# A change to a kernel

A Trainium2 kernel in raw Bass. Each change is traced through the code before it is run; then its result is given, and at the end why.

## The inputs

From the reference program:

~~~python
D_MODEL = 1024
BATCH = 1
SEQ = 512
DEPTH = 1
DEC_BATCH = 8
DEC_SEQ = 1
PAST_LEN = 2048
PAGE_SIZE = 128
N_Q_HEADS = 8
N_KV_HEADS = 2
Q_PER_KV = N_Q_HEADS // N_KV_HEADS
HEAD_DIM = 64
WINDOW = 128
Q_BLOCK = 128
N_BUCKETS = 32
MAX_DISTANCE = 128
N_DELTA_HEADS = 4
DK = 128
DV = 128
CONV_W = 4
CHUNK = 64
N_KEYS = 128
N_EXPERTS = N_KEYS * N_KEYS
PEER_HEADS = 8
PEER_KEY_DIM = 256
PEER_HALF = PEER_KEY_DIM // 2
PEER_TOPK = 16
PEER_BLOCK = 256
RMS_EPS = 1e-6
N_ADA = 6
ATTN_Q_W = N_Q_HEADS * HEAD_DIM
ATTN_KV_W = N_KV_HEADS * HEAD_DIM
DELTA_QK_W = N_DELTA_HEADS * DK
DELTA_V_W = N_DELTA_HEADS * DV
CONV_DIM = 2 * DELTA_QK_W + DELTA_V_W
IN_WIDTHS = (ATTN_Q_W, ATTN_KV_W, ATTN_KV_W, CONV_DIM, N_DELTA_HEADS, N_DELTA_HEADS, DELTA_V_W, D_MODEL, D_MODEL)
IN_W = sum(IN_WIDTHS)
kernel_name = 'hybrid_swa_gdn_peer_step'
~~~

The reference program's inputs, by name, type and shape:

~~~text
x_prompt: float32 [1, 512, 1024]
x_sample: float32 [8, 1, 1024]
cache_swa_k: float32 [1, 8, 128, 2, 64]
cache_swa_v: float32 [1, 8, 128, 2, 64]
state_conv: float32 [1, 8, 3, 1536]
state_delta: float32 [1, 8, 4, 128, 128]
c_prompt: float32 [1, 1024]
c_sample: float32 [8, 1024]
rel_bias: float32 [32, 8]
w_ada: float32 [1, 1024, 6144]
b_ada: float32 [1, 6144]
g_pre_mix: float32 [1, 1024]
g_post_mix: float32 [1, 1024]
g_pre_ffn: float32 [1, 1024]
g_post_ffn: float32 [1, 1024]
w_in: float32 [1, 1024, 4872]
attn_sinks: float32 [1, 8]
w_conv: float32 [1, 4, 1536]
a_log: float32 [1, 4]
dt_bias: float32 [1, 4]
delta_norm: float32 [1, 128]
w_att_out: float32 [1, 512, 1024]
w_delta_out: float32 [1, 512, 1024]
w_out: float32 [1, 1024, 1024]
w_query: float32 [1, 1024, 2048]
sub_keys: float32 [1, 2, 128, 128]
expert_u: float32 [1, 16384, 1024]
expert_v: float32 [1, 16384, 1024]
~~~

## The kernel

This version passes the check below. Parts that the changes do not touch are left out, as marked.

~~~python
from contextlib import ExitStack
from collections import namedtuple
import numpy as np
import concourse.bass as bass
from concourse import mybir
ALU = mybir.AluOpType
ACT = mybir.ActivationFunctionType
AX = mybir.AxisListType
F32 = mybir.dt.float32
U32 = mybir.dt.uint32
P = 128
D = 1024
KT = D // P
SEQ = 512
NT = SEQ // P
NB = 8
TOK = SEQ + NB
CUT = SEQ // 2
PARTS = ((0, CUT), (CUT, TOK))
HQ, HD = 8, 64
HG = 4
DH = 4
CT_N = 12
WIN = 128
NAT_W = 264
PH = 8
TOPK = 16
N_SEARCH = 27
NKEY = 128
SLOTS = 8
EPS = 1e-6
NEG = -1e30
B_ADA1, B_CONV, B_Q, B_Z, B_GA, B_GB, B_ADA2, B_BR, B_QRY = 16, 12, 4, 4, 8, 8, 32, 8, 16
BEHIND = [1] * B_CONV + [2] * B_Q + [1, 2] * 4
C_ID, C_LE, C_GT, C_ONE, C_LVL, C_IOTA, C_TK, C_KT = 0, 128, 256, 384, 512, 1408, 1424, 1432
C_W = 1560
K_BADA, K_GPM, K_GQM, K_GPF, K_GQF, K_CONV, K_DN, K_SINK, K_ALOG, K_DT, K_SINKS = 0, 48, 56, 64, 72, 80, 128, 129, 137, 141, 145
K_W = 146
class Steps:
    def __init__(self, eng, own):
        self.eng, self.own, self.n = eng, own, {}
    def __call__(self, ins, sem=None):
        sem = self.own if sem is None else sem
        ins.then_inc(sem, 1)
        self.n[sem.name] = self.n.get(sem.name, 0) + 1
        self.eng.wait_ge(sem, self.n[sem.name])
class Ring:
    def __init__(self, eng, banks, full, free):
        self.eng, self.banks, self.full, self.free, self.n = eng, banks, full, free, 0
    def to_fill(self):
        if self.n >= len(self.banks):
            self.eng.wait_ge(self.free, self.n - len(self.banks) + 1)
        self.n += 1
        return self.banks[(self.n - 1) % len(self.banks)]
    def to_read(self):
        self.eng.wait_ge(self.full, self.n + 1)
        self.n += 1
        return self.banks[(self.n - 1) % len(self.banks)]
def build(nc, I, O):
    with ExitStack() as ctx:
        def sb(name, shape, dt=F32):
            return ctx.enter_context(nc.sbuf_tensor(name, shape, dt))
        def sem(name):
            return ctx.enter_context(nc.semaphore(name))
        consts = sb("consts", [P, C_W])
        cols = sb("cols", [P, K_W])
        onehot = sb("onehot", [33, 384])
        relx = sb("relx", [33, HQ])
        rels = sb("rels", [33, NB * HQ])
        skt = sb("skt", [P, 2, NKEY])
        cT = sb("cT", [P, KT, 1 + NB])
        adaT = sb("adaT", [P, 6 * KT, 1 + NB])
        small = sb("small", [P, 360])
        zeros = sb("zeros", [P, P])
        bext = sb("bext", [HQ, 384])
# ... lines 76 to 78 left out
        ident, le, gt, ones = (consts[:, c:c + P] for c in (C_ID, C_LE, C_GT, C_ONE))
        X0, HT0, WB0, CT0, KV0, QT0, Z0, GA0, GB0, R0, E0 = (
            0, 5120, 9280, 13376, 19616, 23712, 25792, 27872, 32032, 36192, 44384)
        def at(lo, *shape):
            v = arena[:, lo:lo + int(np.prod(shape))]
            if len(shape) == 2:
                v = v.rearrange("p (a b) -> p a b", b=shape[1])
            if len(shape) == 3:
                v = v.rearrange("p (a b c) -> p a b c", b=shape[1], c=shape[2])
            return v
        x_t = at(X0, NT + 1, D)
        hT = at(HT0, KT, TOK)
        wplace = [at(WB0 + D * i, D) for i in range(4)] + [at(KV0 + D * i, D) for i in range(4)]
        ct = at(CT0, CT_N, TOK)
        qT = at(QT0, 4, TOK)
        zT = at(Z0, DH, TOK)
# ... lines 95 to 118 left out
        v_g1, v_a2, v_s2 = (at(R0 + D * i, D) for i in (0, 1, 2))
        s_g1, s_a2, s_s2 = (at(R0 + D * i, D) for i in (3, 4, 5))
        v_g2, s_g2 = at(R0 + 6144, D), at(R0 + 7168, D)
        t1, t2 = at(E0, D), at(E0 + D, D)
# ... lines 123 to 132 left out
            def __init__(self, lo, lo2, lo3):
                self.s_in, self.s_out = at(lo, 2, NKEY), at(lo + 256, 2, NKEY)
                self.sv, self.si = at(lo + 512, 2, TOPK), at(lo + 544, 2, TOPK).bitcast(U32)
                self.sif, self.pf, self.ee = at(lo + 576, 2, TOPK), at(lo + 608, 2, TOPK), at(lo + 640, 2, TOPK)
                self.pint = at(lo + 672, 2, TOPK).bitcast(U32)
                self.best, self.pos = at(lo + 704, TOPK), at(lo + 720, TOPK).bitcast(U32)
                self.gexp, self.ef = at(lo + 736, TOPK), at(lo + 752, TOPK)
                self.cand, self.cand2 = at(lo2, TOPK * TOPK), at(lo2 + 256, TOPK * TOPK)
                self.hit = at(lo2 + 512, 2, TOPK, TOPK)
                self.nbest, self.gsum = at(lo3, 1), at(lo3 + 1, 1)
# ... lines 143 to 146 left out
        def sm(lo, n):
            return small[:, lo:lo + n]
# ... lines 149 to 165 left out
        dbank = [ctx.enter_context(nc.psum_tensor(f"dbank{i}", [P, 512], F32)) for i in range(4)]
        abank = [ctx.enter_context(nc.psum_tensor(f"abank{i}", [P, 512], F32)) for i in range(2)]
        fsum = [[ctx.enter_context(nc.psum_tensor(f"fsum{i}", [P, 512], F32)) for i in range(2)], dbank[0:2]]
        names = """dring_full dring_free aring_full aring_free w_used consts_in cols_in cT_in x_in wnat_in bias_in
            cst_in keyc_in valc_in sdel_in wout_in xr_in skt_in silu_c ss_ready rms_ready rstd_ready xn_ready hT_ready
            conv_in conv_out silu_out sq_ready rn_ready l2_done nat_ready rels_ready qT_ready kT_ready ext_ready ext_out
            gx_ready beta_ready g_ready nm_ready exp_done prob_ready probT_ready att_done lt_ready kTs_ready
            ex_ready vb_ready mg_ready E_ready L_ready lm_ready a2_ready wt_ready S_ready r_ready vn_ready qs_ready
            o_ready orms_ready on_ready od_done sg_ready sa_ready sp_ready sn_ready vd_ready sd_ready merged_ready dg_ready
            ms_ready mr_ready h2_ready h2T_ready qry_ready h2sb_ready sc_ready best_ready gexp_ready topk_done
            sel_out sel_in gelu_ready w_ready diag_ready gc_ready f_read y_ready
            out_small out_k out_delta out_y dve_turn pool_turn dve_step act_step pool_step""".split()
        s = namedtuple("Semaphores", names)(*(sem(n) for n in names))
        w_full = [sem(f"w_full{i}") for i in range(8)]
        u_in = [sem(f"u_in{i}") for i in range(SLOTS)]
        v_in = [sem(f"v_in{i}") for i in range(SLOTS)]
        u_used = [sem(f"u_used{i}") for i in range(SLOTS)]
        v_used = [sem(f"v_used{i}") for i in range(SLOTS)]
        ROWS = [P] * NT + [NB]
        COL = [t * P for t in range(NT)] + [SEQ]
        def tcols(t):
            return slice(COL[t], COL[t] + ROWS[t])
        def searched(t, h):
            return h * (1 if t < NT - 1 else 2) + PH * t
        def next_heads(t, h):
            if isinstance(h, int) and h == PH - 1:
                return ([], [(t + 1, 0), (NT, 0)], [(t + 1, 0)])[(t < NT - 1) + (t < NT - 2)]
            return [(t, h + 1)] + [(NT, h + 1)] * (t == NT - 1)
        N_AHEAD = B_ADA1 + B_CONV + B_Q + B_Z + B_GA + B_GB + B_ADA2
        N_FIRST = N_AHEAD + B_BR + B_QRY
        PLACE = [n % 8 if n < N_AHEAD else n % 4 for n in range(N_FIRST)] + [2 + m % 2 for m in range(B_QRY)]
        def loads(n):
            return PLACE[:n + 1].count(PLACE[n])
        block = ctx.enter_context(nc.Block())
        @block.sync
        def _(sp):
            for n, place in enumerate(PLACE):
                if place in PLACE[:n]:
                    sp.wait_ge(s.w_used, n - PLACE[:n][::-1].index(place))
                if n == N_FIRST - B_QRY:
                    sp.wait_ge(s.sd_ready, 1)
                    sp.dma_start(wout, I["wout"]).then_inc(s.wout_in, 16)
                sp.dma_start(wplace[place], I["wstream"][n if n < N_FIRST else n - B_QRY]).then_inc(w_full[place], 16)
            for t in range(NT + 1):
                if t == NT - 1:
                    sp.wait_ge(s.topk_done, PH * (NT + 1))
                    for src, tmp in ((eidx, "sidx"), (gate, "sgate")):
                        sp.dma_start(I[tmp], src[0:NB, NT % 2, :]).then_inc(s.sel_out, 16)
                    sp.wait_ge(s.sel_out, 32)
                    for dst, tmp in ((sidx, "sidx"), (sgate, "sgate")):
                        for b in range(NB):
                            sp.dma_start(dst[b * TOPK:(b + 1) * TOPK, :],
                                           I[tmp][b, :].rearrange("(h k) -> k h", k=TOPK), allow_slow_non_contiguous=True).then_inc(s.sel_in, 16)
                sp.wait_ge(s.y_ready, t + 1)
                out = O["yp"][t * P:(t + 1) * P, :] if t < NT else O["ys"]
                sp.dma_start(out, x_t[0:ROWS[t], t, :]).then_inc(s.out_y, 16)
            sp.wait_ge(s.out_y, 16 * (NT + 1))
        @block.gpsimd
        def _(pool):
            step = Steps(pool, s.pool_step)
            pool.dma_start(cT[:, :, :], I["cT"]).then_inc(s.cT_in, 16)
            pool.dma_start(x_t[:, 0:NT, :], I["x"].rearrange("(t p) d -> p t d", p=P)).then_inc(s.x_in, 16)
            pool.dma_start(x_t[0:NB, NT, :], I["xs"]).then_inc(s.x_in, 16)
            pool.dma_start(consts[:, :], I["consts"]).then_inc(s.consts_in, 16)
            pool.dma_start(onehot[:, :], I["onehot"]).then_inc(s.consts_in, 16)
            pool.dma_start(cols[:, :], I["cols"]).then_inc(s.cols_in, 16)
            pool.dma_start(relx[0:32, :], I["rel"]).then_inc(s.cols_in, 16)
            pool.dma_start(cst, I["cst"]).then_inc(s.cst_in, 16)
            pool.wait_ge(s.hT_ready, 1)
            pool.dma_start(wnat, I["wnat"]).then_inc(s.wnat_in, 16)
            pool.dma_start(skt[:, :, :], I["skt"]).then_inc(s.skt_in, 16)
            pool.wait_ge(s.conv_out, CT_N)
            pool.dma_start(O["convp"], cpo[:, :, :]).then_inc(s.out_small, 16)
# ... lines 239 to 250 left out
            pool.wait_ge(s.l2_done, 2 * DH)
            pool.dma_start(bias, bass.AP(tensor=I["skew"].tensor, offset=P - 1,
                                         ap=[[383, P], [P * 384, HQ], [1, 256]])).then_inc(s.bias_in, 16)
            pool.wait_ge(s.hT_ready, KT + 1)
            pool.dma_start(sdel, I["sdel"]).then_inc(s.sdel_in, 16)
            pool.wait_ge(s.S_ready, NT + 1)
            pool.dma_start(O["deltap"], delta[:, :]).then_inc(s.out_delta, 16)
            pool.wait_ge(s.sd_ready, 1)
            pool.dma_start(O["deltas"], sdel).then_inc(s.out_delta, 16)
            pool.wait_ge(s.out_delta, 32)
            pool.dma_start(x_t[:, 0:NT, :], I["x"].rearrange("(t p) d -> p t d", p=P)).then_inc(s.xr_in, 16)
            pool.dma_start(x_t[0:NB, NT, :], I["xs"]).then_inc(s.xr_in, 16)
            pool.wait_ge(s.out_small, 64)
            def fetch(r, a, idx):
# ... lines 265 to 271 left out
                for j in range(SLOTS):
                    pool.indirect_dma_start(uring[j], None, I["eu"],
                                            bass.IndirectOffsetOnAxis(cur[:, a, j:j + 1], 0)).then_inc(u_in[j], 16)
                for j in range(SLOTS):
                    if later:
                        pool.wait_ge(v_used[j], r)
                        pool.sem_inc(s.pool_turn, 1)
                    pool.indirect_dma_start(vring[j], None, I["ev"],
                                            bass.IndirectOffsetOnAxis(cur[:, a, j:j + 1], 0)).then_inc(v_in[j], 16)
            pool.wait_ge(s.h2_ready, NT + 1)
            for t in range(NT):
                def head(h):
                    pool.wait_ge(s.topk_done, searched(t, h) + 1)
                    for a in range(2):
                        fetch(h * 2 + (2 * PH * t + a), a, eidx[:, t % 2, bass.ds(h * TOPK + a * SLOTS, SLOTS)])
# ... lines 287 to 293 left out
        def _(act):
            step = Steps(act, s.act_step)
            ring = Ring(act, abank, s.aring_full, s.aring_free)
            A = act.activation
            def empty(dst, cols_from=slice(0, 512), rows=slice(0, P), func=ACT.Copy, **kw):
                b = ring.to_read()
                src = b[rows, cols_from]
                if len(dst.shape) == 3:
                    src = src.rearrange("p (a q) -> p a q", q=dst.shape[2])
                step(A(dst, src, func, **kw), s.aring_free)
# ... lines 304 to 338 left out
            def gates(n):
                for m in range(gate_at[0], gate_at[0] + n):
                    dst = zT[:, m, :] if m < B_Z else (gaT[:, m - B_Z, :] if m < B_Z + B_GA else gbT[:, m - B_Z - B_GA, :])
                    for lo, hi in PARTS:
                        empty(dst[:, lo:hi], slice(0, hi - lo), func=ACT.Silu if m < B_Z else ACT.Sigmoid)
                gate_at[0] += n
# ... lines 345 to 406 left out
            def norm(i):
                t = i // 2 if i < 2 * (NT + 1) else i - 2 * (NT + 1)
                r = slice(0, ROWS[t])
                act.wait_ge(s.ms_ready, i + 1)
                step(A(rstd[r, 0:1], ssx[r, 0:1], ACT.Sqrt, bias=eps[r, :], scale=1.0 / D), s.mr_ready)
            def transposed(t):
                for g in range(2):
                    empty(h2T[t // 2][:, 4 * g:4 * g + 4, (t % 2) * P:(t % 2 + 1) * P])
            def scores(n):
                rows = ROWS[n]
                if n >= 2:
                    act.wait_ge(s.topk_done, PH * (n - 1))
                for g in range(4):
                    empty(sc[n % 2][0:rows, g * 512:(g + 1) * 512], rows=slice(0, rows))
                act.sem_inc(s.sc_ready, 1)
            def best_exp(count, jobs):
                for i, (n, h) in enumerate(jobs):
                    r, lane = slice(0, ROWS[n]), lanes[i]
                    act.wait_ge(s.best_ready, count + (i + 1))
                    A(lane.gexp[r, :], lane.best[r, :], ACT.Exp, bias=lane.nbest[r, :],
                      accum_out=lane.gsum[r, :]).then_inc(s.gexp_ready, 1)
# ... lines 428 to 446 left out
            def query(h, a):
                act.wait_ge(s.aring_full, h * 2 + (late + a + 1))
                A(qryT[1][:, bass.ds(h * 2 + a, 1), :], late_banks[a][:, 0:TOK - CUT].unsqueeze(1), ACT.Copy).then_inc(s.aring_free, 1)
            def weigh(r, a, base):
                act.wait_ge(u_used[SLOTS - 1], r + 1)
                A(act8[:, a, :], act8[:, a, :], ACT.Gelu).then_inc(s.gelu_ready, 1)
                act.wait_ge(s.w_ready, r + 1)
                for j in range(SLOTS):
                    if not (isinstance(r, int) and r == 0):
                        act.wait_ge(v_used[j], r)
                    A(diag[:, j, 0:base.shape[1]], base, ACT.Copy, scale=w8[:, a, j:j + 1]).then_inc(s.diag_ready, 1)
# ... lines 458 to 460 left out
                def head(h):
                    weigh(h * 2 + 2 * PH * t, 0, ident)
                    if t == 0:
                        query(h, 0)
                    if next_heads(t, h):
                        best_exp(searched(t, h) + (1 if t < NT - 1 else 2), next_heads(t, h))
                    if t and isinstance(h, int) and h == 0:
                        norm(2 * (NT + 1) + t - 1)
                    weigh(h * 2 + (2 * PH * t + 1), 1, ident)
                    if t == 0:
                        query(h, 1)
# ... lines 472 to 486 left out
        def _(pe):
            dring = Ring(pe, dbank, s.dring_full, s.dring_free)
            aring = Ring(pe, abank, s.aring_full, s.aring_free)
            stream = [0]
            def mm(out, lhsT, rhs, first=True, last=True):
                return pe.matmul(out, lhsT, rhs, start=first, stop=last)
            def weights():
                n = stream[0]
                pe.wait_ge(w_full[PLACE[n]], 16 * loads(n))
                stream[0] += 1
                return wplace[PLACE[n]].rearrange("p (k m) -> p k m", m=P)
            def block_before_used(ins):
                if stream[0] > 1:
                    ins.then_inc(s.w_used, 1)
            def project(x, parts=PARTS):
                w = weights()
                for i, (lo, hi) in enumerate(parts):
                    b = aring.to_fill()
                    for k in range(KT):
                        last = mm(b[:, 0:hi - lo], w[:, k, :], x[:, k, lo:hi], k == 0, k == KT - 1)
                        if i == 0 and k == 0:
                            block_before_used(last)
                    last.then_inc(s.aring_full, 1)
            mod_at, mod_bank = [0], [None]
            def modulation(blocks):
                for _ in range(blocks):
                    j = mod_at[0] % KT
                    mod_at[0] += 1
                    if j == 0:
                        mod_bank[0] = dring.to_fill()
                    w = weights()
                    for k in range(KT):
                        last = mm(mod_bank[0][:, 9 * j:9 * j + 9], w[:, k, :], cT[:, k, :], k == 0, k == KT - 1)
                        if k == 0:
                            block_before_used(last)
                    if j == KT - 1:
                        last.then_inc(s.dring_full, 1)
            pe.wait_ge(s.silu_c, 1)
            modulation(B_ADA1)
            pe.wait_ge(s.consts_in, 32)
            pe.wait_ge(s.xn_ready, NT + 1)
            for k in range(KT):
                b = dring.to_fill()
                for t in range(NT):
                    last = pe.transpose(b[:, t * P:(t + 1) * P], x_t[:, t, k * P:(k + 1) * P], ident)
                last.then_inc(s.dring_full, 1)
            b = dring.to_fill()
            for k in range(KT):
                last = pe.transpose(b[:, k * NB:(k + 1) * NB], x_t[0:NB, NT, k * P:(k + 1) * P], consts[0:NB, 0:NB])
            last.then_inc(s.dring_full, 1)
            pe.wait_ge(s.hT_ready, KT + 1)
            for m in range(CT_N):
                project(hT)
# ... lines 540 to 555 left out
            b = aring.to_fill()
            mm(b[0:HQ, 0:384], relx[:, :], onehot[:, :]).then_inc(s.aring_full, 1)
            for m in range(2 * DH):
                pe.wait_ge(s.sq_ready, m + 1)
# ... lines 560 to 674 left out
                def per_head(ring, full, left, right):
                    b = ring.to_fill()
                    for h in range(DH):
                        last = mm(b[:, h * P:(h + 1) * P], left(h), right[:, h * P:(h + 1) * P])
                    last.then_inc(full, 1)
# ... lines 680 to 707 left out
            for h in range(DH):
                last = pe.transpose(b[0:NB, h * P:(h + 1) * P], sdv[12][:, h * NB:(h + 1) * NB], ident)
            last.then_inc(s.dring_full, 1)
            pe.wait_ge(s.sn_ready, 1)
            b = dring.to_fill()
            for h in range(DH):
                last = pe.transpose(b[0:NB, h * P:(h + 1) * P], sdv[8][:, h * NB:(h + 1) * NB], ident)
            last.then_inc(s.dring_full, 1)
            pe.wait_ge(s.sn_ready, 2)
            b = aring.to_fill()
            mm(b[:, 0:32], ones, sdv[10]).then_inc(s.aring_full, 1)
            for h in range(DH):
                pe.wait_ge(s.vd_ready, h + 1)
                for g in range(2):
                    b = dring.to_fill()
                    mm(b[:, :], kn8[:, h * P:(h + 1) * P], at(R0 + 1024 * (h % 2), 1024)[0:NB, g * 512:(g + 1) * 512]).then_inc(s.dring_full, 1)
            pe.wait_ge(s.att_done, 1)
            pe.wait_ge(s.od_done, NT + 1)
            for m in range(B_BR):
                w = weights()
                for lo, hi in PARTS:
                    for k0, x in ((0, attT), (4, odT)):
                        b = dring.to_fill()
                        for k in range(4):
                            last = mm(b[:, 0:hi - lo], w[:, k0 + k, :], x[:, k, lo:hi], k == 0, k == 3)
                            if lo == 0 and k0 == 0 and k == 0:
                                block_before_used(last)
                        last.then_inc(s.dring_full, 1)
            for i, v in enumerate((2, 4, 3, 5)):
                pe.wait_ge(s.dg_ready, i + 1)
                for g in range(2):
                    b = dring.to_fill()
                    mm(b[:, :], ones, t1[:, g * 512:(g + 1) * 512]).then_inc(s.dring_full, 1)
                for g in range(2):
                    b = dring.to_fill()
                    for j in range(4):
                        last = pe.transpose(b[0:NB, j * P:(j + 1) * P], adaT[:, v * KT + 4 * g + j, 1:9], ident)
                    last.then_inc(s.dring_full, 1)
            def mix(t):
                for g in range(2):
                    b = dring.to_fill()
                    for k in range(KT):
                        last = mm(b[0:ROWS[t], :], gaT[:, k, tcols(t)], wout[:, k, g * 512:(g + 1) * 512], k == 0, k == KT - 1)
                    last.then_inc(s.dring_full, 1)
            def transposed(t):
                pe.wait_ge(s.h2_ready, t + 1)
                for g in range(2):
                    b = aring.to_fill()
                    for j in range(4):
                        last = pe.transpose(b[:, j * P:(j + 1) * P], h2[:, t, (4 * g + j) * P:(4 * g + j + 1) * P], ident)
                    last.then_inc(s.aring_full, 1)
            def scores(n):
                part, lo = (n // 2, (n % 2) * P) if n < NT else (1, SEQ - CUT)
                for g in range(4):
                    b = aring.to_fill()
                    for e in range(4):
                        m = 4 * g + e
                        last = mm(b[0:ROWS[n], e * P:(e + 1) * P], qryT[part][:, m, lo:lo + ROWS[n]], skt[:, m % 2, :])
                    last.then_inc(s.aring_full, 1)
            pe.wait_ge(s.merged_ready, KT)
            pe.wait_ge(s.wout_in, 16)
            for t in range(NT + 1):
# ... lines 770 to 791 left out
            def query(h, a):
                w = wplace[2 + a].rearrange("p (k m) -> p k m", m=P)
                pe.wait_ge(w_full[2 + a], h * 16 + 16 * loads(N_FIRST + a))
                pe.wait_ge(s.aring_free, h * 2 + (late + a - 1))
                for k in range(KT):
                    last = mm(late_banks[a][:, 0:TOK - CUT], w[:, k, :], h2T[1][:, k, :], k == 0, k == KT - 1)
                    if k == 0:
                        block_before_used(last)
                last.then_inc(s.aring_full, 1)
            def clear(n):
                if n == 1:
                    pe.wait_ge(s.dring_free, dring.n)
                if n >= 2:
                    pe.wait_ge(s.f_read, n - 1)
                for g in range(2):
                    pe.matmul(fsum[n % 2][g][:, :], zeros[:, :], consts[:, 0:512], start=True, stop=False, skip_group_check=True)
            def add_round(n, r, cols_):
                for j in range(SLOTS):
                    pe.wait_ge(s.diag_ready, r * SLOTS + (j + 1))
                    pe.wait_ge(v_in[j], r * 16 + 16)
                    for g in range(2):
                        last = pe.matmul(fsum[n % 2][g][0:cols_, :], diag[:, j, 0:cols_], vring[j][:, g * 512:(g + 1) * 512],
                                         start=False, stop=False, skip_group_check=True)
                    last.then_inc(v_used[j], 1)
# ... lines 816 to 821 left out
                def head(h):
                    for a in range(2):
                        if t == 0:
                            query(h, a)
                        add_round(t, h * 2 + (2 * PH * t + a), P)
# ... lines 827 to 836 left out
        def _(dve):
            step = Steps(dve, s.dve_step)
            ring = Ring(dve, dbank, s.dring_full, s.dring_free)
            TT, TS, STT, TTR = dve.tensor_tensor, dve.tensor_scalar, dve.scalar_tensor_tensor, dve.tensor_tensor_reduce
            copy, recip = dve.tensor_copy, dve.reciprocal
            def bc(v, axis, n):
                shape = list(v.shape)
                shape.insert(axis, n)
                return v.unsqueeze(axis).to_broadcast(shape)
            def three(v, q=P):
                return v.rearrange("p (a q) -> p a q", q=q)
            step(dve.memset(ubuf, 0.0))
# ... lines 849 to 857 left out
            for t in range(NT + 1):
                dve.wait_ge(s.rms_ready, t + 1)
                step(recip(rstd[0:ROWS[t], t:t + 1], rstd[0:ROWS[t], t:t + 1]), s.rstd_ready)
            def modulation(v):
                a = adaT[:, v * KT:(v + 1) * KT, :]
                b = ring.to_read()
                step(TT(a, b[:, 0:72].rearrange("p (k c) -> p k c", c=9),
                        bc(cols[:, K_BADA + v * KT:K_BADA + (v + 1) * KT], 2, 9), ALU.add), s.dring_free)
                gain = {1: K_GPM, 2: K_GQM, 4: K_GPF, 5: K_GQF}.get(v)
                if gain is not None:
                    step(STT(a, a, 1.0 if v in (1, 4) else 0.0, bc(cols[:, gain:gain + KT], 2, 9), ALU.add, ALU.mult))
            dve.wait_ge(s.cols_in, 32)
            modulation(0)
            modulation(1)
            for k in range(KT):
                b = ring.to_read()
                step(TS(hT[:, k, 0:SEQ], b[:, :], adaT[:, KT + k, 0:1], adaT[:, k, 0:1], ALU.mult, ALU.add), s.dring_free)
                dve.sem_inc(s.hT_ready, 1)
            b = ring.to_read()
            step(TT(hT[:, :, SEQ:TOK], three(b[:, 0:KT * NB], NB), adaT[:, KT:2 * KT, 1:9], ALU.mult), s.dring_free)
            step(TT(hT[:, :, SEQ:TOK], hT[:, :, SEQ:TOK], adaT[:, 0:KT, 1:9], ALU.add), s.hT_ready)
            step(copy(rels[:, :].rearrange("p (b h) -> p b h", h=HQ), bc(relx[:, :], 1, NB)), s.rels_ready)
            dve.wait_ge(s.cst_in, 16)
            for m in range(CT_N):
                dve.wait_ge(s.conv_in, m + 1)
                u = ubuf[:, m % 2, :]
                us = u[:, 515:547].rearrange("p (b i) -> p b i", i=4)
                step(copy(us[:, :, 0:3], cst[:, m, :, :]))
# ... lines 886 to 893 left out
                            step(STT(out, src, w, out, ALU.mult, ALU.add))
                        else:
                            step(STT(out, src, w, out, ALU.mult, ALU.add), s.conv_out)
            for m in range(2 * DH + 1):
                if m < 2 * DH:
                    dve.wait_ge(s.silu_out, m + 1)
                    step(TT(sqb[:, m % 2, :], ct[:, m, :], ct[:, m, :], ALU.mult), s.sq_ready)
                if m >= 1:
                    dve.wait_ge(s.rn_ready, m)
                    r = rnb[:, (m - 1) % 2, :]
                    step(recip(r, r))
                    step(TT(ct[:, m - 1, :], ct[:, m - 1, :], r, ALU.mult), s.l2_done)
            for v in range(2, 6):
                modulation(v)
            dve.wait_ge(s.nat_ready, NT + 1)
            step(TT(gtmp, nat[:, :, 256:260], bc(cols[:, K_DT:K_DT + 4], 1, NT + 1), ALU.add), s.gx_ready)
            dve.wait_ge(s.beta_ready, 1)
# ... lines 911 to 959 left out
            def spread(ch):
                step(TT(three(mgt[:, ch % 2, :]), bc(gt, 1, DH), bc(gg[:, ch, :], 2, P), ALU.mult), s.mg_ready)
# ... lines 962 to 1045 left out
            dve.sem_inc(s.sd_ready, 1)
            dve.wait_ge(s.sa_ready, 2)
            step(recip(rr, rr))
            step(TT(oo, oo, rr, ALU.mult))
# ... lines 1050 to 1055 left out
                        step(TT(v, v, b[:, 0:hi - lo], ALU.mult), s.dring_free)
                step(TT(gaT[:, m, :], gaT[:, m, :], gbT[:, m, :], ALU.add), s.merged_ready)
            dve.wait_ge(s.out_small, 64)
            for v, vp_, vs_ in ((2, v_g1, s_g1), (4, v_a2, s_a2), (3, v_s2, s_s2), (5, v_g2, s_g2)):
                step(TT(three(t1), bc(ident, 1, KT), bc(adaT[:, v * KT:(v + 1) * KT, 0], 2, P), ALU.mult), s.dg_ready)
                for dst, r in ((vp_, P), (vs_, NB)):
                    for g in range(2):
                        b = ring.to_read()
                        step(copy(dst[0:r, g * 512:(g + 1) * 512], b[0:r, :]), s.dring_free)
            def mean_square(src, r, k):
                step(TTR(t2[r, :], src, src, 1.0, 0.0, ALU.mult, ALU.add, ssx[r, 0:1]), s.ms_ready)
                dve.wait_ge(s.mr_ready, k)
                step(recip(rstd[r, 0:1], rstd[r, 0:1]))
# ... lines 1069 to 1082 left out
            def search(jobs, count, base):
# ... lines 1084 to 1086 left out
                def after(*keys, bare=False):
                    dve.wait_ge(s.dve_step, base + max(last.get(k, 0) for k in keys))
                    if bare and looped:
                        dve.sem_inc(s.dve_turn, 1)
                def did(key, ins):
                    ins.then_inc(s.dve_step, 1)
                    steps_done[0] += 1
                    last[key] = steps_done[0]
# ... lines 1095 to 1110 left out
                H = [(i, n, slice(0, ROWS[n]), h, lanes[i]) for i, (n, h) in enumerate(jobs)]
# ... lines 1112 to 1154 left out
            def dots(r, a, x, g):
                for j in range(SLOTS):
                    dve.wait_ge(u_in[j], r * 16 + 16)
                    TTR(uring[j], uring[j], x, 1.0, 0.0, ALU.mult, ALU.add, act8[:, a, j:j + 1]).then_inc(u_used[j], 1)
                dve.wait_ge(s.gelu_ready, r + 1)
                TT(w8[:, a, :], act8[:, a, :], g, ALU.mult).then_inc(s.w_ready, 1)
            steps = [0]
            def next_step(ins):
                ins.then_inc(s.dve_step, 1)
                steps[0] += 1
                dve.wait_ge(s.dve_step, steps[0])
            def finish(t, g2):
                r = slice(0, ROWS[t])
                dve.wait_ge(v_used[SLOTS - 1], 2 * PH * (t + 1) if t < NT else 2 * PH * NT + 1)
                next_step(copy(t1[r, 0:512], fsum[t % 2][0][r, :]))
                step(copy(t1[r, 512:1024], fsum[t % 2][1][r, :]), s.f_read)
                step(TTR(t2[r, :], t1[r, :], t1[r, :], 1.0, 0.0, ALU.mult, ALU.add, ssx[r, 0:1]), s.ms_ready)
                dve.wait_ge(s.mr_ready, 2 * (NT + 1) + t + 1)
                next_step(recip(rstd[r, 0:1], rstd[r, 0:1]))
                next_step(STT(t1[r, :], t1[r, :], rstd[r, 0:1], g2[r, :], ALU.mult, ALU.mult))
                step(TT(x_t[r, t, :], x_t[r, t, :], t1[r, :], ALU.add), s.y_ready)
# ... lines 1176 to 1183 left out
            for t in range(NT):
                lanes_in_use = 1 + (t == NT - 1)
                def head(h, base):
                    for a in range(2):
                        r = h * 2 + (2 * PH * t + a)
                        if not (isinstance(r, int) and r == 0):
                            dve.wait_ge(s.w_ready, r)
                        copy(gcur[:, :], gate[:, t % 2, bass.ds(h * TOPK + a * SLOTS, SLOTS)]).then_inc(s.gc_ready, 1)
                        dve.wait_ge(s.gc_ready, r + 1)
                        dots(r, a, h2[:, t, :], gcur[:, :])
# ... lines 1194 to 1212 left out
def layout(a):
    f = lambda v: np.ascontiguousarray(v, dtype=np.float32)
    blocks = lambda w: w.reshape(KT, P, -1, P).transpose(2, 1, 0, 3)
    w_in, w_ada = a["w_in"][0], a["w_ada"][0]
    aq, ak, av, conv, dec, bb, z, g_a, g_b = np.split(w_in, np.cumsum([512, 128, 128, 1536, 4, 4, 512, 1024]), axis=1)
    pair = [h * HD + i for g in range(HG) for h in (g, g + HG) for i in range(HD)]
    ada = blocks(w_ada)
    branch = np.concatenate([a["w_att_out"][0][pair], a["w_delta_out"][0]], axis=0)
    ahead = np.concatenate([blocks(conv), blocks(aq[:, pair]), blocks(z), blocks(g_a), blocks(g_b)])
    order, later = [], iter(ada[B_ADA1:])
    for i, block in enumerate(ahead):
        order += [block] + [next(later) for _ in range(BEHIND[i] if i < len(BEHIND) else 0)]
    wstream = np.concatenate([ada[:B_ADA1], np.stack(order), blocks(branch), blocks(a["w_query"][0])], axis=0)
    tile = lambda v: v.reshape(-1, P).T
    cols = np.concatenate(
        [tile(a["b_ada"][0]), tile(a["g_pre_mix"][0]), tile(a["g_post_mix"][0]), tile(a["g_pre_ffn"][0]), tile(a["g_post_ffn"][0]),
         a["w_conv"][0].reshape(4, CT_N, P).transpose(2, 1, 0).reshape(P, -1), tile(a["delta_norm"][0]),
         np.broadcast_to(a["attn_sinks"][0], (P, 8)), np.broadcast_to(a["a_log"][0], (P, 4)), np.broadcast_to(a["dt_bias"][0], (P, 4)),
         np.tile(a["attn_sinks"][0], 16)[:, None]], axis=1)
    c = np.concatenate([a["c_prompt"], a["c_sample"]], axis=0)
    return {
        "cT": f(c.T.reshape(KT, P, 1 + NB).transpose(1, 0, 2)),
        "x": f(a["x_prompt"][0]), "xs": f(a["x_sample"][:, 0]),
        "wstream": f(wstream), "wnat": f(np.concatenate([ak, av, dec, bb], axis=1).reshape(KT, P, NAT_W).transpose(1, 0, 2)),
        "wout": f(a["w_out"][0].reshape(KT, P, D).transpose(1, 0, 2)),
        "cols": f(cols), "rel": f(a["rel_bias"]),
        "cst": f(a["state_conv"][0].reshape(NB, 3, CT_N, P).transpose(3, 2, 0, 1)),
        "kc": f(a["cache_swa_k"][0].reshape(NB, WIN, P)), "vc": f(a["cache_swa_v"][0].reshape(NB, WIN, P)),
        "sdel": f(a["state_delta"][0].transpose(2, 1, 0, 3)),
        "skt": f(a["sub_keys"][0].transpose(2, 0, 1)),
        "eu": f(a["expert_u"][0]), "ev": f(a["expert_v"][0]),
    }
def constants():
    r, c = np.arange(P)[:, None], np.arange(P)[None, :]
    out = [r == c, r <= c, r > c, np.ones((P, P))]
    for lv in range(7):
        m = 1 << lv
        out.append((r // (2 * m) == c // (2 * m)) & (r % (2 * m) >= m) & (c % (2 * m) < m))
    out.append(np.broadcast_to(np.arange(TOPK), (P, TOPK)))
    out.append(r // TOPK == c[:, 0:NB])
    out.append((c // TOPK == r) & (r < NB))
    onehot = np.zeros((33, 384), np.float32)
    for i in range(384):
        d = 255 - i
        if 0 <= d < WIN:
            big = 16 + int(np.log(np.float32(max(d, 1)) / np.float32(16)) / np.float32(np.log(8.0)) * np.float32(16))
            onehot[d if d < 16 else min(big, 31), i] = 1.0
        else:
            onehot[32, i] = 1.0
    return {"consts": np.concatenate([np.asarray(o, np.float32) for o in out], axis=1), "onehot": onehot}
OUTS = {"yp": (SEQ, D), "ys": (NB, D), "kp": (WIN, P), "vp": (WIN, P), "convp": (P, CT_N, 3), "deltap": (P, 512),
        "ks": (NB, WIN, P), "vs": (NB, WIN, P), "convs": (P, CT_N, NB, 3), "deltas": (P, DH, NB, P)}
def kernel(**inputs):
# ... lines 1266 to 1269 left out
    arrays.update(constants())
    ins = {k: nc.dram_tensor("in_" + k, v.shape, F32, kind="ExternalInput").ap() for k, v in arrays.items()}
    ins["skew"] = nc.dram_tensor("skew", (HQ, P, 384), F32, kind="Internal").ap()
    ins["sidx"] = nc.dram_tensor("sidx", (NB, P), U32, kind="Internal").ap()
    ins["sgate"] = nc.dram_tensor("sgate", (NB, P), F32, kind="Internal").ap()
    outs = {k: nc.dram_tensor("out_" + k, v, F32, kind="ExternalOutput").ap() for k, v in OUTS.items()}
    build(nc, ins, outs)
# ... lines 1277 to 1286 left out
~~~

## The check

Each version is built for the chip and then run in the instruction-level simulator with its race detector on. The run must end, and the outputs must be finite and agree with the reference within bounds. A version can fail by a data race, a semaphore race, a deadlock, NaN or inf, wrong values, a read of memory that it has not written, or a refusal by the build. The simulator fills memory that was never written with NaN and refuses most reads of bytes that still belong to an earlier tile.

## Change 1, to the kernel above

~~~diff
--- before.py
+++ after.py
@@ -34,8 +34,10 @@
 BEHIND = [1] * B_CONV + [2] * B_Q + [1, 2] * 4
 C_ID, C_LE, C_GT, C_ONE, C_LVL, C_IOTA, C_TK, C_KT = 0, 128, 256, 384, 512, 1408, 1424, 1432
 C_W = 1560
-K_BADA, K_GPM, K_GQM, K_GPF, K_GQF, K_CONV, K_DN, K_SINK, K_ALOG, K_DT, K_SINKS = 0, 48, 56, 64, 72, 80, 128, 129, 137, 141, 145
-K_W = 146
+K_CONV, K_DN, K_SINK, K_ALOG, K_DT, K_SINKS = 0, 48, 49, 57, 61, 65
+K_W = 66
+NCOND = 1 + NB
+CHUNK = 4
 class Steps:
     def __init__(self, eng, own):
         self.eng, self.own, self.n = eng, own, {}
@@ -68,8 +70,8 @@
         relx = sb("relx", [33, HQ])
         rels = sb("rels", [33, NB * HQ])
         skt = sb("skt", [P, 2, NKEY])
-        cT = sb("cT", [P, KT, 1 + NB])
-        adaT = sb("adaT", [P, 6 * KT, 1 + NB])
+        cT = sb("cT", [P, KT, NCOND])
+        adaT = sb("adaT", [P, 2 * KT, NCOND])
         small = sb("small", [P, 360])
         zeros = sb("zeros", [P, P])
         bext = sb("bext", [HQ, 384])
@@ -88,7 +90,9 @@
             return v
         x_t = at(X0, NT + 1, D)
         hT = at(HT0, KT, TOK)
-        wplace = [at(WB0 + D * i, D) for i in range(4)] + [at(KV0 + D * i, D) for i in range(4)]
+        wplace = [at(WB0 + D * i, D) for i in range(4)]
+        brow1, brow2 = at(GA0 + 2 * D, 2 * D)[0:NCOND], at(GB0, 4 * D)[0:NCOND]
+        grow, mrow1, mrow2 = at(KV0, 4 * D)[0:NCOND], at(Z0, 2 * D)[0:NCOND], at(X0, 4 * D)[0:NCOND]
         ct = at(CT0, CT_N, TOK)
         qT = at(QT0, 4, TOK)
         zT = at(Z0, DH, TOK)
@@ -171,12 +175,12 @@
             conv_in conv_out silu_out sq_ready rn_ready l2_done nat_ready rels_ready qT_ready kT_ready ext_ready ext_out
             gx_ready beta_ready g_ready nm_ready exp_done prob_ready probT_ready att_done lt_ready kTs_ready
             ex_ready vb_ready mg_ready E_ready L_ready lm_ready a2_ready wt_ready S_ready r_ready vn_ready qs_ready
-            o_ready orms_ready on_ready od_done sg_ready sa_ready sp_ready sn_ready vd_ready sd_ready merged_ready dg_ready
+            o_ready orms_ready on_ready od_done sg_ready sa_ready sp_ready sn_ready vd_ready sd_ready merged_ready rows_in brow_in mrow_ready mrows_ready mod_out mod_in
             ms_ready mr_ready h2_ready h2T_ready qry_ready h2sb_ready sc_ready best_ready gexp_ready topk_done
             sel_out sel_in gelu_ready w_ready diag_ready gc_ready f_read y_ready
             out_small out_k out_delta out_y dve_turn pool_turn dve_step act_step pool_step""".split()
         s = namedtuple("Semaphores", names)(*(sem(n) for n in names))
-        w_full = [sem(f"w_full{i}") for i in range(8)]
+        w_full = [sem(f"w_full{i}") for i in range(4)]
         u_in = [sem(f"u_in{i}") for i in range(SLOTS)]
         v_in = [sem(f"v_in{i}") for i in range(SLOTS)]
         u_used = [sem(f"u_used{i}") for i in range(SLOTS)]
@@ -191,9 +195,8 @@
             if isinstance(h, int) and h == PH - 1:
                 return ([], [(t + 1, 0), (NT, 0)], [(t + 1, 0)])[(t < NT - 1) + (t < NT - 2)]
             return [(t, h + 1)] + [(NT, h + 1)] * (t == NT - 1)
-        N_AHEAD = B_ADA1 + B_CONV + B_Q + B_Z + B_GA + B_GB + B_ADA2
-        N_FIRST = N_AHEAD + B_BR + B_QRY
-        PLACE = [n % 8 if n < N_AHEAD else n % 4 for n in range(N_FIRST)] + [2 + m % 2 for m in range(B_QRY)]
+        N_FIRST = B_ADA1 + B_CONV + B_Q + B_Z + B_GA + B_GB + B_ADA2 + B_BR + B_QRY
+        PLACE = [n % 4 for n in range(N_FIRST)] + [2 + m % 2 for m in range(B_QRY)]
         def loads(n):
             return PLACE[:n + 1].count(PLACE[n])
         block = ctx.enter_context(nc.Block())
@@ -223,15 +226,20 @@
         @block.gpsimd
         def _(pool):
             step = Steps(pool, s.pool_step)
+            def row(lo, n):
+                return bass.AP(tensor=I["rows"].tensor, offset=lo, ap=[[0, NCOND], [1, n]])
             pool.dma_start(cT[:, :, :], I["cT"]).then_inc(s.cT_in, 16)
             pool.dma_start(x_t[:, 0:NT, :], I["x"].rearrange("(t p) d -> p t d", p=P)).then_inc(s.x_in, 16)
             pool.dma_start(x_t[0:NB, NT, :], I["xs"]).then_inc(s.x_in, 16)
             pool.dma_start(consts[:, :], I["consts"]).then_inc(s.consts_in, 16)
+            pool.dma_start(brow1, row(0, 2 * D)).then_inc(s.rows_in, 16)
+            pool.dma_start(grow, row(6 * D, 4 * D)).then_inc(s.rows_in, 16)
             pool.dma_start(onehot[:, :], I["onehot"]).then_inc(s.consts_in, 16)
             pool.dma_start(cols[:, :], I["cols"]).then_inc(s.cols_in, 16)
             pool.dma_start(relx[0:32, :], I["rel"]).then_inc(s.cols_in, 16)
             pool.dma_start(cst, I["cst"]).then_inc(s.cst_in, 16)
             pool.wait_ge(s.hT_ready, 1)
+            pool.dma_start(brow2, row(2 * D, 4 * D)).then_inc(s.brow_in, 16)
             pool.dma_start(wnat, I["wnat"]).then_inc(s.wnat_in, 16)
             pool.dma_start(skt[:, :, :], I["skt"]).then_inc(s.skt_in, 16)
             pool.wait_ge(s.conv_out, CT_N)
@@ -251,12 +259,17 @@
             pool.wait_ge(s.l2_done, 2 * DH)
             pool.dma_start(bias, bass.AP(tensor=I["skew"].tensor, offset=P - 1,
                                          ap=[[383, P], [P * 384, HQ], [1, 256]])).then_inc(s.bias_in, 16)
-            pool.wait_ge(s.hT_ready, KT + 1)
+            pool.wait_ge(s.mrows_ready, 8)
+            pool.dma_start(I["mod"], mrow2).then_inc(s.mod_out, 16)
+            pool.wait_ge(s.mod_out, 16)
             pool.dma_start(sdel, I["sdel"]).then_inc(s.sdel_in, 16)
             pool.wait_ge(s.S_ready, NT + 1)
             pool.dma_start(O["deltap"], delta[:, :]).then_inc(s.out_delta, 16)
             pool.wait_ge(s.sd_ready, 1)
             pool.dma_start(O["deltas"], sdel).then_inc(s.out_delta, 16)
+            for i, (v, vs_) in enumerate(((v_g1, s_g1), (v_s2, s_s2), (v_a2, s_a2), (v_g2, s_g2))):
+                pool.dma_start(v, bass.AP(tensor=I["mod"].tensor, offset=i * D, ap=[[0, P], [1, D]])).then_inc(s.mod_in, 16)
+                pool.dma_start(vs_[0:NB, :], I["mod"][1:NCOND, i * D:(i + 1) * D]).then_inc(s.mod_in, 16)
             pool.wait_ge(s.out_delta, 32)
             pool.dma_start(x_t[:, 0:NT, :], I["x"].rearrange("(t p) d -> p t d", p=P)).then_inc(s.xr_in, 16)
             pool.dma_start(x_t[0:NB, NT, :], I["xs"]).then_inc(s.xr_in, 16)
@@ -510,20 +523,26 @@
             mod_at, mod_bank = [0], [None]
             def modulation(blocks):
                 for _ in range(blocks):
-                    j = mod_at[0] % KT
+                    q = mod_at[0] % CHUNK
                     mod_at[0] += 1
-                    if j == 0:
+                    if q == 0:
                         mod_bank[0] = dring.to_fill()
-                    w = weights()
-                    for k in range(KT):
-                        last = mm(mod_bank[0][:, 9 * j:9 * j + 9], w[:, k, :], cT[:, k, :], k == 0, k == KT - 1)
-                        if k == 0:
+                    w = weights().rearrange("p k m -> p (k m)")
+                    for e in range(2):
+                        last = mm(mod_bank[0][0:NCOND, :], cT[:, 2 * q + e, :], w[:, e * 512:(e + 1) * 512],
+                                  q == 0 and e == 0, q == CHUNK - 1 and e == 1)
+                        if e == 0:
                             block_before_used(last)
-                    if j == KT - 1:
+                    if q == CHUNK - 1:
                         last.then_inc(s.dring_full, 1)
             pe.wait_ge(s.silu_c, 1)
             modulation(B_ADA1)
             pe.wait_ge(s.consts_in, 32)
+            pe.wait_ge(s.mrow_ready, 4)
+            b = dring.to_fill()
+            for k in range(2 * KT):
+                last = pe.transpose(b[:, NCOND * k:NCOND * (k + 1)], mrow1[:, k * P:(k + 1) * P], consts[0:NCOND, 0:NCOND])
+            last.then_inc(s.dring_full, 1)
             pe.wait_ge(s.xn_ready, NT + 1)
             for k in range(KT):
                 b = dring.to_fill()
@@ -733,16 +752,6 @@
                             if lo == 0 and k0 == 0 and k == 0:
                                 block_before_used(last)
                         last.then_inc(s.dring_full, 1)
-            for i, v in enumerate((2, 4, 3, 5)):
-                pe.wait_ge(s.dg_ready, i + 1)
-                for g in range(2):
-                    b = dring.to_fill()
-                    mm(b[:, :], ones, t1[:, g * 512:(g + 1) * 512]).then_inc(s.dring_full, 1)
-                for g in range(2):
-                    b = dring.to_fill()
-                    for j in range(4):
-                        last = pe.transpose(b[0:NB, j * P:(j + 1) * P], adaT[:, v * KT + 4 * g + j, 1:9], ident)
-                    last.then_inc(s.dring_full, 1)
             def mix(t):
                 for g in range(2):
                     b = dring.to_fill()
@@ -858,17 +867,25 @@
             for t in range(NT + 1):
                 dve.wait_ge(s.rms_ready, t + 1)
                 step(recip(rstd[0:ROWS[t], t:t + 1], rstd[0:ROWS[t], t:t + 1]), s.rstd_ready)
-            def modulation(v):
-                a = adaT[:, v * KT:(v + 1) * KT, :]
+            def modulation(c):
+                v, half = c // 2, slice(512 * c, 512 * (c + 1))
+                out, bias_ = (mrow1[:, half], brow1[:, half]) if v < 2 else (
+                    mrow2[:, 512 * (c - 4):512 * (c - 3)], brow2[:, 512 * (c - 4):512 * (c - 3)])
+                gain = {1: 0, 2: 1, 4: 2, 5: 3}.get(v)
+                done = s.mrow_ready if v < 2 else s.mrows_ready
                 b = ring.to_read()
-                step(TT(a, b[:, 0:72].rearrange("p (k c) -> p k c", c=9),
-                        bc(cols[:, K_BADA + v * KT:K_BADA + (v + 1) * KT], 2, 9), ALU.add), s.dring_free)
-                gain = {1: K_GPM, 2: K_GQM, 4: K_GPF, 5: K_GQF}.get(v)
-                if gain is not None:
-                    step(STT(a, a, 1.0 if v in (1, 4) else 0.0, bc(cols[:, gain:gain + KT], 2, 9), ALU.add, ALU.mult))
-            dve.wait_ge(s.cols_in, 32)
-            modulation(0)
-            modulation(1)
+                if gain is None:
+                    step(TT(out, b[0:NCOND, :], bias_, ALU.add), s.dring_free)
+                    dve.sem_inc(done, 1)
+                else:
+                    g = grow[:, gain * D + 512 * (c % 2):gain * D + 512 * (c % 2) + 512]
+                    step(TT(out, b[0:NCOND, :], bias_, ALU.add), s.dring_free)
+                    step(STT(out, out, 1.0 if v in (1, 4) else 0.0, g, ALU.add, ALU.mult), done)
+            dve.wait_ge(s.rows_in, 32)
+            for c in range(4):
+                modulation(c)
+            b = ring.to_read()
+            step(copy(adaT[:, :, :], b[:, 0:2 * KT * NCOND].rearrange("p (k c) -> p k c", c=NCOND)), s.dring_free)
             for k in range(KT):
                 b = ring.to_read()
                 step(TS(hT[:, k, 0:SEQ], b[:, :], adaT[:, KT + k, 0:1], adaT[:, k, 0:1], ALU.mult, ALU.add), s.dring_free)
@@ -876,9 +893,13 @@
             b = ring.to_read()
             step(TT(hT[:, :, SEQ:TOK], three(b[:, 0:KT * NB], NB), adaT[:, KT:2 * KT, 1:9], ALU.mult), s.dring_free)
             step(TT(hT[:, :, SEQ:TOK], hT[:, :, SEQ:TOK], adaT[:, 0:KT, 1:9], ALU.add), s.hT_ready)
+            dve.wait_ge(s.cols_in, 32)
             step(copy(rels[:, :].rearrange("p (b h) -> p b h", h=HQ), bc(relx[:, :], 1, NB)), s.rels_ready)
             dve.wait_ge(s.cst_in, 16)
+            dve.wait_ge(s.brow_in, 16)
             for m in range(CT_N):
+                if m in (5, 9):
+                    modulation(4 + m // 8)
                 dve.wait_ge(s.conv_in, m + 1)
                 u = ubuf[:, m % 2, :]
                 us = u[:, 515:547].rearrange("p (b i) -> p b i", i=4)
@@ -894,17 +915,21 @@
                             step(STT(out, src, w, out, ALU.mult, ALU.add))
                         else:
                             step(STT(out, src, w, out, ALU.mult, ALU.add), s.conv_out)
+            modulation(6)
             for m in range(2 * DH + 1):
                 if m < 2 * DH:
                     dve.wait_ge(s.silu_out, m + 1)
                     step(TT(sqb[:, m % 2, :], ct[:, m, :], ct[:, m, :], ALU.mult), s.sq_ready)
+                if m == 1:
+                    modulation(7)
+                    modulation(8)
                 if m >= 1:
                     dve.wait_ge(s.rn_ready, m)
                     r = rnb[:, (m - 1) % 2, :]
                     step(recip(r, r))
                     step(TT(ct[:, m - 1, :], ct[:, m - 1, :], r, ALU.mult), s.l2_done)
-            for v in range(2, 6):
-                modulation(v)
+            for c in range(9, 12):
+                modulation(c)
             dve.wait_ge(s.nat_ready, NT + 1)
             step(TT(gtmp, nat[:, :, 256:260], bc(cols[:, K_DT:K_DT + 4], 1, NT + 1), ALU.add), s.gx_ready)
             dve.wait_ge(s.beta_ready, 1)
@@ -1056,12 +1081,7 @@
                         step(TT(v, v, b[:, 0:hi - lo], ALU.mult), s.dring_free)
                 step(TT(gaT[:, m, :], gaT[:, m, :], gbT[:, m, :], ALU.add), s.merged_ready)
             dve.wait_ge(s.out_small, 64)
-            for v, vp_, vs_ in ((2, v_g1, s_g1), (4, v_a2, s_a2), (3, v_s2, s_s2), (5, v_g2, s_g2)):
-                step(TT(three(t1), bc(ident, 1, KT), bc(adaT[:, v * KT:(v + 1) * KT, 0], 2, P), ALU.mult), s.dg_ready)
-                for dst, r in ((vp_, P), (vs_, NB)):
-                    for g in range(2):
-                        b = ring.to_read()
-                        step(copy(dst[0:r, g * 512:(g + 1) * 512], b[0:r, :]), s.dring_free)
+            dve.wait_ge(s.mod_in, 128)
             def mean_square(src, r, k):
                 step(TTR(t2[r, :], src, src, 1.0, 0.0, ALU.mult, ALU.add, ssx[r, 0:1]), s.ms_ready)
                 dve.wait_ge(s.mr_ready, k)
@@ -1216,7 +1236,7 @@
     w_in, w_ada = a["w_in"][0], a["w_ada"][0]
     aq, ak, av, conv, dec, bb, z, g_a, g_b = np.split(w_in, np.cumsum([512, 128, 128, 1536, 4, 4, 512, 1024]), axis=1)
     pair = [h * HD + i for g in range(HG) for h in (g, g + HG) for i in range(HD)]
-    ada = blocks(w_ada)
+    ada = w_ada.reshape(KT // 2, 2, P, -1, 512).transpose(3, 0, 2, 1, 4).reshape(-1, P, KT, P)
     branch = np.concatenate([a["w_att_out"][0][pair], a["w_delta_out"][0]], axis=0)
     ahead = np.concatenate([blocks(conv), blocks(aq[:, pair]), blocks(z), blocks(g_a), blocks(g_b)])
     order, later = [], iter(ada[B_ADA1:])
@@ -1225,7 +1245,7 @@
     wstream = np.concatenate([ada[:B_ADA1], np.stack(order), blocks(branch), blocks(a["w_query"][0])], axis=0)
     tile = lambda v: v.reshape(-1, P).T
     cols = np.concatenate(
-        [tile(a["b_ada"][0]), tile(a["g_pre_mix"][0]), tile(a["g_post_mix"][0]), tile(a["g_pre_ffn"][0]), tile(a["g_post_ffn"][0]),
+        [
          a["w_conv"][0].reshape(4, CT_N, P).transpose(2, 1, 0).reshape(P, -1), tile(a["delta_norm"][0]),
          np.broadcast_to(a["attn_sinks"][0], (P, 8)), np.broadcast_to(a["a_log"][0], (P, 4)), np.broadcast_to(a["dt_bias"][0], (P, 4)),
          np.tile(a["attn_sinks"][0], 16)[:, None]], axis=1)
@@ -1236,6 +1256,7 @@
         "wstream": f(wstream), "wnat": f(np.concatenate([ak, av, dec, bb], axis=1).reshape(KT, P, NAT_W).transpose(1, 0, 2)),
         "wout": f(a["w_out"][0].reshape(KT, P, D).transpose(1, 0, 2)),
         "cols": f(cols), "rel": f(a["rel_bias"]),
+        "rows": f(np.concatenate([a["b_ada"][0], a["g_pre_mix"][0], a["g_post_mix"][0], a["g_pre_ffn"][0], a["g_post_ffn"][0]]))[None],
         "cst": f(a["state_conv"][0].reshape(NB, 3, CT_N, P).transpose(3, 2, 0, 1)),
         "kc": f(a["cache_swa_k"][0].reshape(NB, WIN, P)), "vc": f(a["cache_swa_v"][0].reshape(NB, WIN, P)),
         "sdel": f(a["state_delta"][0].transpose(2, 1, 0, 3)),
@@ -1270,6 +1291,7 @@
     arrays.update(constants())
     ins = {k: nc.dram_tensor("in_" + k, v.shape, F32, kind="ExternalInput").ap() for k, v in arrays.items()}
     ins["skew"] = nc.dram_tensor("skew", (HQ, P, 384), F32, kind="Internal").ap()
+    ins["mod"] = nc.dram_tensor("mod", (NCOND, 4 * D), F32, kind="Internal").ap()
     ins["sidx"] = nc.dram_tensor("sidx", (NB, P), U32, kind="Internal").ap()
     ins["sgate"] = nc.dram_tensor("sgate", (NB, P), F32, kind="Internal").ap()
     outs = {k: nc.dram_tensor("out_" + k, v, F32, kind="ExternalOutput").ap() for k, v in OUTS.items()}
~~~

### Trace

1. The diff in order.
- Constants: `K_W` 146 to 66; new `NCOND` = 9, `CHUNK` = 4.
- `adaT` shrinks to 16 columns of 9; `wplace` 8 to 4; new arena views `brow1`, `brow2`, `grow`, `mrow1`, `mrow2`.
- Semaphores: `dg_ready` goes; `rows_in`, `brow_in`, `mrow_ready`, `mrows_ready`, `mod_out`, `mod_in` arrive; `w_full` becomes 4.
- `PLACE` becomes n % 4 for all first blocks.
- Pool: loads of `brow1`, `grow`, `brow2`; a trip of `mrow2` through DRAM `mod`; eight loads into `v_*`/`s_*` in R0.
- PE: modulation swaps operands, transposes `mrow1`, drops the gain broadcasts.
- DVE: modulation by 512-column chunk, reads moved earlier, `mod_in` wait in place of the broadcast loop.
- Host: `ada` relaid, `rows` added, `cols` cut; DRAM `mod` added.

2. Columns. Without the first 80, conv takes 0..47, `K_DN` 48, sinks 49..56, `K_ALOG` 57..60, `K_DT` 61..64, `K_SINKS` 65. The sum is 66. The offsets match the concatenation.

3. Weight stream. Before block n enters its place, SP waits `w_used` >= n - 3. Block n-4 was the previous tenant; n-3 completed blocks include it. For n=4 the wait is 1, raised by block 1's first matmul. The ahead part is 16+12+4+4+8+8+32 = 84 blocks, and from block 84 on the place is n % 4 before and after the change, so blocks 84..107 keep their places. At n=108, place 2 was last held by 106, and the wait is 107. PE's `loads(n)` follows the same list. Closed.

4. Is the weight layout right for the swapped matmul? `reshape(4,2,128,12,512).transpose(3,0,2,1,4)` gives [chunk, q, p, e, 512]; flattened, block 4c+q holds rows (2q+e)*128+p. PE multiplies `cT[:, 2 * q + e, :]` by `w[:, e * 512:(e + 1) * 512]`. At q=0,e=0 start is true; at q=3,e=1 stop is true. Output is 9 partitions by 512 fp32, one 2 KiB bank, within the Trainium skill's PSUM rule of one bank per matmul. Two slots of 512 fill the 1024-word place. Correct.

5. Counts of chunks. Sixteen first blocks give 4 chunks, and `mrow_ready` receives four increments: two `sem_inc`, two from STT. The other 32 blocks give chunks 4..11, and `mrows_ready` receives eight. `Steps` does not count the `sem_inc` calls, so chunk 2's own wait asks only >= 1 while the value is already 2. Does an unfenced STT hurt? Chunk 3 writes another half, and no printed DVE line reads `mrow1` again. PE waits for 4, which needs both STTs. For chunks 8..11 the DVE waits are 3,4,5,6, equally early, but Pool waits for 8 and needs all. The in-place STT follows a TT fenced by counted `dring_free`. The suspicion closes on the totals.

6. Ring order at the start. PE fills chunks 0..3 in `dbank` 0..3, then the `mrow1` transposes in bank 0, then eight hT banks and the sample bank. DVE reads four chunks, then `copy(adaT...)`, then the same hT sequence. The sixteen transposes write 144 columns of one bank, each from [9,128] with a 9x9 identity. `adaT` gets v=0 at 0..7 and v=1 at 8..15, as the hT lines index it. PE waits `consts_in` before the identity is read. Matches.

7. Ring order later. `BEHIND` places one block after each conv projection, so chunks 4,5,6 end at m = 3,7,11. DVE takes chunk 4 at m=5, chunk 5 at m=9 (9//8 = 1), chunk 6 after the loop. Does DVE at m=5 wait for something that waits for it? PE at m=3 needs only earlier ubuf work from DVE, already done. Two blocks per Q projection finish 7 and 8, read at m=1 before `rn_ready` 1; PE's `sq_ready` loop is printed after the `relx` matmul. The PE call lines between are left out; from the stream order Q precedes Z and the gates. Chunks 9..11 are read where `modulation(5)` was read, so they demand nothing later of PE than before. Three fills fit four banks. No cycle is visible.

8. New rows, first reads. `rows_in` reaches 32 through `brow1` and `grow`; DVE waits for it before chunk 0. `brow_in` 16 is awaited before chunk 4. Gain indices 0,1,2,3 for v=1,2,4,5 follow the order of `rows` from 6D. `relx` is read by DVE after the moved `cols_in` wait, which also precedes conv weights. All written before use.

9. Arena overlaps. `mrow1` is 25792..27840, inside zT; ACT writes zT only after a PE projection issued after the transposes, and PE completes in order. `brow1` is 29920..31968 inside gaT, read before `mrow_ready` 4, hence before gaT's producer. `mrow2` is 0..4096 of x_t; chunk 4 is written after all hT banks were consumed. Then `pool.wait_ge(s.mrows_ready, 8)` and `mod_out` 16 precede the `sdel` load, so its removed `hT_ready` wait is implied. Closed.

10. `brow2` (32032..36128) lies in gbT, and `grow` (19616..23712) fills KV. Both are read for chunks 9..11 after the l2 loop. Can ACT's `gates` write gbT, or another write enter KV, before that? PE fills chunk 11 before the last GA blocks, but a fill does not order DVE's read. The lines that place these writes are left out, so no failure can be followed; this stays the riskiest access.

11. The `mod` trip. Columns i*D hold v = 2,3,4,5, loaded to `v_g1`, `v_s2`, `v_a2`, `v_g2`: gate, shift, scale, gate. Row 0 is broadcast with step 0, rows 1..8 go to samples. Eight DMAs give `mod_in` 128, awaited by DVE. The write landed by `mod_out`, as the Trainium skill's DMA page requires for a dependent DMA.

12. R0 is now overwritten straight after `sd_ready` 1, while the old DVE copies came after merging and `out_small` 64. Printed R0 users, the PE matmuls on `R0 + 1024 * (h % 2)`, feed DVE work before `dve.sem_inc(s.sd_ready, 1)`. The places of `oo`, `rr` and the small output sources are left out. No printed overlap follows.

13. Removed loop. `dg_ready` loses both its increment and its wait; four rounds of eight fills lose eight reads each... corrected: each round had four fills and four reads, sixteen on both sides. `clear(1)` uses `dring.n`, which follows the new count.

14. Weighing: arithmetic, layouts, counters and rings agree. The riskiest new accesses are the late reads of `brow2` and `grow` and the early R0 loads; `mrows_ready` 8 orders the former before `sdel`, and `sd_ready` 1 orders the latter after the printed R0 reads. Should it fail, a data race there is the likeliest form. A pass is forecast, with moderate confidence.

Verdict before the run: it passes the check (chance of passing: 62 in 100).

### Result

The version passed the check.

## Why change 1 passed

A near version failed with a data race:

~~~text
RaceCondition: Single-core race (core 0)
READ(relx) without proper synchronization with prior op WRITE(relx) that updates cols_in to 32, but this READ only waited on cols_in >= 0. The prior op is SDMA packets on SWDGE queue 0 (qPoolDynamic) engines 0,1,2,3,4,5,6,7,8,9,10,11,12,13,14,15 (#8 on engine 0).
Prior Instruction I-339 :  PL DMACopy out=[dt.float32@relx_set:[[8, 32], [1, 8]]] in=[dt.float32@in_rel_set:[[8, 32], [1, 8]]] queue=qPoolDynamic mode=Copy oob_is_err=True cce_op=AluOpType.bypass single_packet=False ant_dge_precooked=False  update:S[cols_in]+=16
[cut]
~~~

From that version to this one:

~~~diff
--- before.py
+++ after.py
@@ -176,5 +176,5 @@
             gx_ready beta_ready g_ready nm_ready exp_done prob_ready probT_ready att_done lt_ready kTs_ready
             ex_ready vb_ready mg_ready E_ready L_ready lm_ready a2_ready wt_ready S_ready r_ready vn_ready qs_ready
-            o_ready orms_ready on_ready od_done sg_ready sa_ready sp_ready sn_ready vd_ready sd_ready merged_ready rows_in mrow_ready mrows_ready mod_out mod_in
+            o_ready orms_ready on_ready od_done sg_ready sa_ready sp_ready sn_ready vd_ready sd_ready merged_ready rows_in brow_in mrow_ready mrows_ready mod_out mod_in
             ms_ready mr_ready h2_ready h2T_ready qry_ready h2sb_ready sc_ready best_ready gexp_ready topk_done
             sel_out sel_in gelu_ready w_ready diag_ready gc_ready f_read y_ready
@@ -240,5 +240,5 @@
             pool.dma_start(cst, I["cst"]).then_inc(s.cst_in, 16)
             pool.wait_ge(s.hT_ready, 1)
-            pool.dma_start(brow2, row(2 * D, 4 * D)).then_inc(s.rows_in, 16)
+            pool.dma_start(brow2, row(2 * D, 4 * D)).then_inc(s.brow_in, 16)
             pool.dma_start(wnat, I["wnat"]).then_inc(s.wnat_in, 16)
             pool.dma_start(skt[:, :, :], I["skt"]).then_inc(s.skt_in, 16)
@@ -894,8 +894,8 @@
             step(TT(hT[:, :, SEQ:TOK], three(b[:, 0:KT * NB], NB), adaT[:, KT:2 * KT, 1:9], ALU.mult), s.dring_free)
             step(TT(hT[:, :, SEQ:TOK], hT[:, :, SEQ:TOK], adaT[:, 0:KT, 1:9], ALU.add), s.hT_ready)
+            dve.wait_ge(s.cols_in, 32)
             step(copy(rels[:, :].rearrange("p (b h) -> p b h", h=HQ), bc(relx[:, :], 1, NB)), s.rels_ready)
             dve.wait_ge(s.cst_in, 16)
-            dve.wait_ge(s.cols_in, 32)
-            dve.wait_ge(s.rows_in, 48)
+            dve.wait_ge(s.brow_in, 16)
             for m in range(CT_N):
                 if m in (5, 9):
~~~

The most fragile edit moves `dve.wait_ge(s.cols_in, 32)`. In the kernel before the change it stood ahead of `modulation(0)`, so every later DVE read of `relx` or `cols` was covered. The row-wise modulation no longer reads `cols`, so the wait could move down, but `step(copy(rels[:, :]...` still reads `relx`. The near version had the wait after that copy. Its message fits this pair, though the line naming the reading instruction is cut: it names the `relx` DMACopy that brings `cols_in` to 32, and a READ that "only waited on cols_in >= 0".

The passing version puts the wait just before the copy. Two DMAs of 16 each feed `cols_in`, so 32 means both have landed. The deciding rule is in the message, and the Trainium skill's DMA page agrees that only the full completion count shows landed data. The waits already passed, such as `rows_in` 32, belong to other DMAs and say nothing about `relx`.

The split into `brow_in` is not what the message is about. The `brow2` load follows `pool.wait_ge(s.hT_ready, 1)`, which DVE raises only after its `rows_in` 32 wait, so a shared count would likely be ordered too (that half alone not run).

On a chip. No chip run of this version is shown, and a pass in the simulator leaves that open.

The trace in hindsight. Step 8 decided it with "`relx` is read by DVE after the moved `cols_in` wait", though in one line and without weighing it as the riskiest read. Step 13's count of eight was corrected within the step to four fills and four reads per round, sixteen in all.

Steps 7, 10 and 12 rested partly on left-out lines: the PE call order, the writers of gbT and KV, and other users of R0. Step 14's `mrows_ready` 8 orders the `brow2` and `grow` reads before `sdel`, but does not show who overwrites those buffers, so it does not close step 10. The pass settles these doubts for the simulator's check only.

To carry over. When a wait on a semaphore shared by several loads moves later because its first reader vanished, list every buffer those loads fill and check that the wait still precedes each one's first remaining read on that engine.
